# A change to a kernel

A Trainium2 kernel in raw Bass. Each change is traced through the code before it is run; then its result is given, and at the end why.

## The inputs

From the reference program:

~~~python
D_MODEL = 1024
BATCH = 1
SEQ = 512
DEPTH = 4
DEC_BATCH = 1
DEC_SEQ = 64
PAST_LEN = 256
CHUNK = 64
N_MIXERS = 3
N_SB = (DEPTH + 2) // 3
N_CONV = (DEPTH + 1) // 3
N_GLA = DEPTH // 3
SB_HEADS = 16
SB_HEAD_DIM = D_MODEL // SB_HEADS
SB_Q_BLOCK = 128
CONV_WIDTH = 3
GLA_HEADS = 4
GLA_KEY_DIM = D_MODEL // 2
GLA_VALUE_DIM = D_MODEL
GLA_DK = GLA_KEY_DIM // GLA_HEADS
GLA_DV = GLA_VALUE_DIM // GLA_HEADS
GLA_GATE_RANK = 16
GLA_GATE_NORMALIZER = 16.0
GLA_IN_DIM = 2 * GLA_KEY_DIM + 2 * GLA_VALUE_DIM + GLA_GATE_RANK
MLP_HIDDEN = 4 * D_MODEL
NORM_EPS = 1e-6
kernel_name = 'hybrid_stickbreak_shortconv_gla_stream_step'
_drawn_inputs = setup_inputs
def setup_inputs(seed: int = 0) -> dict:
    key = jax.random.key(seed)
    ks = jax.random.split(key, 24)
    f32 = jnp.float32
    def nrm(k, shape, scale=1.0):
        return jax.random.normal(k, shape, f32) * scale
    def w(k, shape, fan_in):
        return jax.random.normal(k, shape, f32) * (fan_in ** -0.5)
    def gain(k, shape):
        return 1.0 + 0.1 * jax.random.normal(k, shape, f32)
    return {
        'x_prompt': nrm(ks[0], (BATCH, SEQ, D_MODEL)),
        'x_sample': nrm(ks[1], (DEC_BATCH, DEC_SEQ, D_MODEL)),
        'cache_sb_k': nrm(ks[2], (N_SB, DEC_BATCH, PAST_LEN, SB_HEADS, SB_HEAD_DIM)),
        'cache_sb_v': nrm(ks[3], (N_SB, DEC_BATCH, PAST_LEN, SB_HEADS, SB_HEAD_DIM)),
        'state_conv': nrm(ks[4], (N_CONV, DEC_BATCH, CONV_WIDTH - 1, D_MODEL)),
        'state_gla': nrm(ks[5], (N_GLA, DEC_BATCH, GLA_HEADS, GLA_DK, GLA_DV), 0.5),
        'norm_mix': gain(ks[6], (DEPTH, D_MODEL)),
        'norm_mlp': gain(ks[7], (DEPTH, D_MODEL)),
        'sb_w_qkv': w(ks[8], (N_SB, D_MODEL, 3 * D_MODEL), D_MODEL),
        'sb_w_o': w(ks[9], (N_SB, D_MODEL, D_MODEL), D_MODEL),
        'conv_w_in': w(ks[10], (N_CONV, D_MODEL, 3 * D_MODEL), D_MODEL),
        'conv_w': w(ks[11], (N_CONV, CONV_WIDTH, D_MODEL), CONV_WIDTH),
        'conv_w_out': w(ks[12], (N_CONV, D_MODEL, D_MODEL), D_MODEL),
        'gla_w_in': w(ks[13], (N_GLA, D_MODEL, GLA_IN_DIM), D_MODEL),
        'gla_w_gk2': w(ks[14], (N_GLA, GLA_GATE_RANK, GLA_KEY_DIM), GLA_GATE_RANK),
        'gla_b_gk': nrm(ks[15], (N_GLA, GLA_KEY_DIM), 0.1),
        'gla_norm': gain(ks[16], (N_GLA, GLA_DV)),
        'gla_w_o': w(ks[17], (N_GLA, GLA_VALUE_DIM, D_MODEL), GLA_VALUE_DIM),
        'mlp_w_up': w(ks[18], (DEPTH, D_MODEL, MLP_HIDDEN), D_MODEL),
        'mlp_w_down': w(ks[19], (DEPTH, MLP_HIDDEN, D_MODEL), MLP_HIDDEN),
        'norm_final': gain(ks[20], (D_MODEL,)),
    }
def setup_inputs(seed=0):
    import zlib
    import numpy as np
    out = dict(_drawn_inputs(seed))
    spreads = {}
    factors = {}
    for name, (base, spread) in spreads.items():
        noise = np.random.default_rng([zlib.crc32(name.encode()), seed]).standard_normal(out[name].shape)
        drawn = base * np.exp(spread * noise) if base else spread * noise
        out[name] = __import__('jax').numpy.asarray(drawn.astype(out[name].dtype))
    for name, factor in factors.items():
        out[name] = (out[name] * factor).astype(out[name].dtype)
    return out
~~~

## The kernel

This version passes the check below. Parts that the changes do not touch are left out, as marked.

~~~python
from contextlib import ExitStack
import concourse.bass as bass
from concourse import mybir
F32 = mybir.dt.float32
F32R = mybir.dt.float32r
BF16 = mybir.dt.bfloat16
U8 = mybir.dt.uint8
ALU = mybir.AluOpType
ACT = mybir.ActivationFunctionType
P = 128
EPS = 1e-6
CLAMP = 2.0 ** 62
MASKED = -1e30
TRI = 8.0
D = 1024
KC = D // P
TP = 512
TS = 64
T = TP + TS
HALF = T // 2
NT = 5
SLAB = 256
HEADS = 16
HD = 64
PAST = 256
IN_SLABS = 3 * D // SLAB
OUT_SLABS = D // SLAB
GROUPS = 4
LAYER_SLABS = IN_SLABS + OUT_SLABS + GROUPS * 2 * OUT_SLABS
SLABS = 4 * LAYER_SLABS
V_MIX, V_MLP, V_FIN, V_CONV, V_BG, V_GN, V_STATE, V_ROWS = 0, 32, 64, 72, 96, 100, 102, 118
ZC = [0, 512, 1024, 1472]
COLS = 1472
GH = 4
GDK, GDV = 128, 256
GT = GH * T
TB_X, TB_VEC, TB_SB0, TB_GV, TB_GK, TB_SB3, TB_Y, TB_END = 0, 9, 10, 34, 44, 49, 73, 83
LEVELS = [0, 32, 16, 8, 4, 2, 1, 64]
def first_slab(layer):
    return layer * LAYER_SLABS
def batches_before(b, parity):
    return (b + 1 - parity) // 2
def trunk(nc, x_prompt, x_sample, cache_sb_k, cache_sb_v, state_conv, state_gla, norm_mix, norm_mlp, sb_w_qkv, sb_w_o,
          conv_w_in, conv_w, conv_w_out, gla_w_in, gla_w_gk2, gla_b_gk, gla_norm, gla_w_o, mlp_w_up, mlp_w_down,
          norm_final, y_prompt, y_sample, sb_k_p, sb_v_p, sb_k_s, sb_v_s, conv_p, conv_s, gla_p, gla_s):
    with ExitStack() as ctx:
        def sb(name, shape, dt):
            return ctx.enter_context(nc.sbuf_tensor(name, shape, dt))
        def sem(name):
            return ctx.enter_context(nc.semaphore(name))
# ... lines 51 to 53 left out
        X = sb("X", [P, KC, T], F32)
        big = sb("big", [P, 3 * KC, T], F32)
        rstd = sb("rstd", [P, T], F32)
        vec = sb("vec", [P, V_ROWS], F32)
        ident = sb("ident", [P, P], F32)
        identb = sb("identb", [P, P], BF16)
        negones = sb("negones", [P, P], F32)
        negtri = sb("negtri", [P, P], F32)
        maskb = sb("maskb", [P, 192], BF16)
        zerob = sb("zerob", [P, TS], BF16)
        mask01 = sb("mask01", [P, 192], F32)
# ... lines 65 to 70 stand in the diff
        wlo = sb("wlo", [P, 2, KC, SLAB], F32R)
        mixs = passing("mixs", [P, 9216], F32)
        ahi = sb("ahi", [P, KC, T], F32R)
        alo = sb("alo", [P, KC, T], F32R)
        stg = passing("stg", [P, 9216], F32)
        rankw = passing("rankw", [P, 2, KC, P], F32R)
        hhi = sb("hhi", [P, KC, T], F32R)
        hlo = sb("hlo", [P, KC, T], F32R)
        bank = [ctx.enter_context(nc.psum_tensor(f"bank{i}", [P, 512], F32)) for i in range(8)]
        def flat(a, b):
            return big[:, a:b, :].rearrange("p c t -> p (c t)")
        relu_t = [big[:, 16, :], big[:, 17, :]]
        sq_h = [big[:, 18, :], big[:, 19, :]]
        sq_x, ssq, ms, lt = (big[:, c, :] for c in (20, 21, 22, 23))
# ... lines 85 to 88 left out
        acc_free = sem("acc_free")
        sq_ready, ssq_add, xg_hi, xg_ready = sem("sq_ready"), sem("ssq_add"), sem("xg_hi"), sem("xg_ready")
        norm_sum, norm_v, norm_a = sem("norm_sum"), sem("norm_v"), sem("norm_a")
        hid_sq, hid_hi, hid_ready = sem("hid_sq"), sem("hid_hi"), sem("hid_ready")
        mix_hi, mix_ready = sem("mix_hi"), sem("mix_ready")
        x_in = [sem(f"x_in{i}") for i in range(NT)]
        vec_in, const_ready, pool_step = sem("vec_in"), sem("const_ready"), sem("pool_step")
        tp_ready, ev_v, ev_a = sem("tp_ready"), sem("ev_v"), sem("ev_a")
# ... lines 97 to 110 left out
        o_mm, o_out, s_mm, s_new, gsum = sem("o_mm"), sem("o_out"), sem("s_mm"), sem("s_new"), sem("gsum")
        stored = sem("stored")
        kv_stored = sem("kv_stored")
        y_ev = sem("y_ev")
        def cols(w):
# ... lines 116 to 129 stand in the diff
        CV = mixs[:, 5120:7168].rearrange("p (j f) -> p j f", j=2)
        CKT = mixs[:, 7168:9216].rearrange("p (c k) -> p c k", c=KC)
        scr = flat(16, 24)
        ebuf = [scr[:, 0:COLS], scr[:, COLS:2 * COLS], e2[:, :]]
        carry = [scr[:, 2 * COLS:2 * COLS + 768], scr[:, 2 * COLS + 768:2 * COLS + 1536]]
        zbank = [bank[0:3], bank[3:6]]
        obank, osbank = bank[6], bank[7]
        U = mixs[:, 0:KC * 580].rearrange("p (c t) -> p c t", c=KC)
# ... lines 138 to 145 left out
        ats = stg[0:TS, 8960:9216].rearrange("p (h t) -> p h t", h=GH)
# ... lines 147 to 149 left out
        KD_t = stg[:, 0:2560].rearrange("p (t f) -> p t f", t=NT)
        SP_ = stg[:, 2560:3584].rearrange("p (h e) -> p h e", h=GH)
        Q, K = flat(0, 4), flat(4, 8)
        QI, KD = flat(16 - 8, 16 - 4), flat(16 - 4, 16)
        O = big[:, 0:KC, :]
        SQ = big[:, 8:16, :]
# ... lines 156 to 161 stand in the diff
            for t in range(NT):
# ... lines 163 to 173 stand in the diff
                load(base + IN_SLABS, mix_out[layer], OUT_SLABS)
                for g in range(GROUPS):
                    b = base + IN_SLABS + OUT_SLABS + 2 * OUT_SLABS * g
                    load(b, cols(mlp_w_up[layer][:, g * D:(g + 1) * D]), OUT_SLABS)
                    load(b + OUT_SLABS, cols(mlp_w_down[layer][g * D:(g + 1) * D, :]), OUT_SLABS)
            sp.wait_ge(kv_stored, 16 * 8)
            sp.wait_ge(stored, 16 * STORES)
# ... lines 181 to 219 stand in the diff
                                  ident[0:TS, 0:TS])
            mm.then_inc(tp_ready, 1)
            pe.wait_ge(vec_in, 16 * VEC_DMAS)
            bank_free(TB_VEC)
            pe.transpose(bank[1][:, 0:V_ROWS], e2[0:V_ROWS, 0:P], ident[0:V_ROWS, 0:V_ROWS]).then_inc(tp_ready, 1)
            def wait_evacuated(b):
                pe.wait_ge(ev_v, batches_before(b, 0))
                pe.wait_ge(ev_a, batches_before(b, 1))
            def to_token_major(b0, src, first_chunk):
                for n in range(10):
                    t, g = n // 2, n % 2
                    b = b0 + n
                    bank_free(b)
                    w = P if t < 4 else TS
                    for c in range(4):
                        mm = pe.transpose(bank[b % 8][0:w, c * P:(c + 1) * P],
                                          src[:, first_chunk + 4 * g + c, t * P:t * P + w], ident[:])
# ... lines 237 to 243 stand in the diff
                    b = b0 + 10 + n
                    bank_free(b)
                    for i in range(4):
                        c, j = 2 * n + i // 2, i % 2
                        mm = pe.transpose(bank[b % 8][:, i * P:(i + 1) * P], CK[:, j, c * P:(c + 1) * P], ident[:])
                    mm.then_inc(tp_ready, 1)
                to_token_major(b0 + 14, big, 8)
                wait_evacuated(b0 + 24)
                first = HEADS * sb_index
# ... lines 253 to 269 left out
                def cumulative(h):
                    z, s, cr = zbank[h % 2], ebuf[h % 3], carry[h % 2]
                    pe.wait_ge(sp_masked, first + h + 1)
                    acc = lambda b, lo, hi, w, m: pe.matmul(z[b][:, lo:hi], w, m, start=False, stop=False,
# ... lines 274 to 281 left out
                    acc(2, 256, 448, identb[:], maskb[:]).then_inc(r_ready, 1)
                    pe.wait_ge(carried, first + h + 1)
                    acc(1, 128, 512, negones[:], cr[:, 384:768]).then_inc(r_ready, 1)
                    acc(0, 128, 512, negones[:], cr[:, 0:384]).then_inc(r_ready, 1)
                def weighted_values(h):
                    p, r, a = h // 2, HD * (h % 2), ebuf[h % 3]
                    hc = slice(h * HD, (h + 1) * HD)
                    pe.wait_ge(a_ready, 3 * (first + h) + 3)
# ... lines 290 to 301 left out
                    av(osbank, 0, TS, VT[0:TS, 4, hc], a[0:TS, 1408:1472], False, True).then_inc(av_done, 1)
# ... lines 303 to 310 left out
            def linear_attention(layer):
                pe.wait_ge(rank_lo, 1)
                for k in range(KC):
                    for w, a in ((0, ahi), (0, alo), (1, ahi)):
                        for h in range(2):
# ... lines 316 to 322 stand in the diff
                    for h in range(2):
                        mm = pe.matmul(bank[2 * c + h][:, 0:HALF], wgk[:, c * P:(c + 1) * P],
                                       gkl[:, h * HALF:(h + 1) * HALF], start=True, stop=True)
                    mm.then_inc(gk_mm, 1)
                pe.wait_ge(gv, 4)
                to_token_major(TB_GV, big, 8)
                wait_evacuated(TB_GV + 10)
                n = 0
                for li, half in enumerate(LEVELS):
# ... lines 332 to 337 left out
                    for h in range(GH + (half != 64)):
# ... lines 339 to 341 left out
                        if h < GH:
                            for t in range(4):
                                cs = slice(h * T + t * P, h * T + (t + 1) * P)
                                mm = pe.matmul(b[:, t * P:(t + 1) * P], ks[:, cs], qs[:, cs], start=True, stop=True)
                        else:
                            for g in range(GH):
                                cs = slice(g * T + TP, (g + 1) * T)
                                mm = pe.matmul(b[0:TS, g * TS:(g + 1) * TS], ks[:, cs], qs[:, cs], start=True, stop=True)
                        mm.then_inc(gl_mm, 1)
# ... lines 351 to 353 left out
                for t in range(NT):
# ... lines 355 to 357 left out
                    for h in range(GH):
                        mm = pe.transpose(bank[b % 8][0:w, h * P:(h + 1) * P], KD[:, h * T + t * P:h * T + t * P + w],
                                          ident[:])
                    mm.then_inc(tp_ready, 1)
                wait_evacuated(TB_GK + 5)
                pe.wait_ge(gs_in, 16)
                for t in range(NT):
# ... lines 365 to 373 left out
                    for h in range(GH):
                        for j in range(2):
# ... lines 376 to 382 left out
                            mm = pe.matmul(out, VT[0:w, t, h * GDV + j * P:h * GDV + (j + 1) * P], a,
                                           start=(t == 0), stop=True)
                    mm.then_inc(o_mm, 1)
                    for h in range(GH):
                        mm = pe.matmul(bs[h // 2][:, (h % 2) * GDV:(h % 2 + 1) * GDV], KD_t[0:w, t, h * P:(h + 1) * P],
                                       VT[0:w, t, h * GDV:(h + 1) * GDV], start=True, stop=True)
                    mm.then_inc(s_mm, 1)
                pe.wait_ge(o_out, NT)
                pe.wait_ge(s_new, 4 * NT)
                pe.wait_ge(ga, GA_SQ)
                for h in range(GH):
                    for half in range(2):
                        for j in range(2):
                            mm = pe.matmul(bank[2 * h + half][:, 0:HALF], negones[:],
                                           SQ[:, 2 * h + j, half * HALF:(half + 1) * HALF], start=(j == 0), stop=(j == 1))
# ... lines 398 to 449 stand in the diff
                act.wait_ge(norm_a, 2 * i + 1)
                act.activation(rstd[:], lt, ACT.Exp, scale=-0.5).then_inc(norm_a, 1)
            def nothing(s, m):
                pass
            def evacuate(b, dst, src):
                act.wait_ge(tp_ready, b + 1)
                act.activation(dst, src, ACT.Copy).then_inc(ev_a, 1)
            for c in range(1, KC, 2):
                evacuate(c, X[:, c, 0:TP], bank[c][:, :])
# ... lines 459 to 469 stand in the diff
                    if b % 2:
                        t, g = n // 2, n % 2
                        w = P if t < 4 else TS
                        evacuate(b, dst[0:w, t, g * 512:(g + 1) * 512], bank[b % 8][0:w, :])
            def stick_breaking(layer, sb_index):
                b0 = TB_SB0 if sb_index == 0 else TB_SB3
                token_major(b0, VT)
# ... lines 477 to 481 left out
                act.wait_ge(ev_v, batches_before(b0 + 24, 0))
                act.wait_ge(ev_a, batches_before(b0 + 24, 1))
                first = HEADS * sb_index
                def soft(h):
# ... lines 486 to 489 left out
                    for b in range(3):
                        act.wait_ge(z_ready, 3 * H + b + 1)
                        act.activation(e[:, ZC[b]:ZC[b + 1]], z[b][:, 0:ZC[b + 1] - ZC[b]], ACT.Exp,
                                       scale=1 / TRI).then_inc(e_ready, 1)
                    act.wait_ge(clamped, H + 1)
                    act.activation(e, e, ACT.Ln, bias=1.0).then_inc(l_ready, 1)
                def weights(h):
# ... lines 497 to 499 left out
                    for n, b in enumerate((2, 1, 0)):
                        act.wait_ge(r_ready, 3 * H + (1, 2, 3)[n])
                        act.activation(e[:, ZC[b]:ZC[b + 1]], z[b][:, 0:ZC[b + 1] - ZC[b]], ACT.Exp,
                                       scale=1 / TRI).then_inc(a_ready, 1)
                def output(p):
                    act.wait_ge(av_done, first + 2 * p + 2)
# ... lines 506 to 522 left out
            def linear_attention(layer):
# ... lines 524 to 534 left out
                act.wait_ge(ev_a, batches_before(TB_GV + 10, 1))
# ... lines 536 to 541 left out
                for li, half in enumerate(LEVELS):
                    if half:
                        act.wait_ge(lv_d, li)
                        d = d3[:, :, 0:TP] if half == 64 else dt_
                        act.activation(d, d, ACT.Exp, scale=1 / 16).then_inc(lv_e, 1)
# ... lines 547 to 551 left out
                for t in range(NT):
                    act.wait_ge(o_mm, t + 1)
                    bo = bank[0:2] if t % 2 == 0 else bank[4:6]
                    if t < 4:
                        for g in range(2):
                            mm = act.activation(O[:, 4 * g:4 * g + 4, t * P:(t + 1) * P],
                                                bo[g][:, :].rearrange("p (c t) -> p c t", c=4), ACT.Copy)
                    else:
                        mm = act.activation(O[:, :, TP:T], bo[0][:, :].rearrange("p (c t) -> p c t", c=8), ACT.Copy)
                    mm.then_inc(o_out, 1)
                act.wait_ge(o_out, NT)
# ... lines 563 to 565 left out
                step(RG, Cs, ACT.Ln)
                act.wait_ge(ga, GA_SQ + 1)
                step(RG, RG, ACT.Exp, scale=-0.5)
                act.wait_ge(gsum, GH)
                step(SQ[:, :, :], G[:, :, :], ACT.Exp, scale=-1.0)
                act.wait_ge(stored, 16 * 6)
                for c in range(KC):
                    act.wait_ge(g_ready, KC + c + 1)
# ... lines 574 to 623 stand in the diff
                dve.scalar_tensor_tensor(at(alo, j), at(X, j), g, at(ahi, j).bitcast(F32), ALU.mult,
                                         ALU.subtract).then_inc(xg_ready, 1)
            def refine(y, mean, tmp, done, before):
                dve.tensor_tensor(tmp, y, y, ALU.mult).then_inc(done, 1)
                dve.wait_ge(done, before + 1)
                dve.tensor_tensor(tmp, tmp, mean, ALU.mult).then_inc(done, 1)
                dve.wait_ge(done, before + 2)
                dve.tensor_scalar(tmp, tmp, -0.5, 1.5, ALU.mult, ALU.add).then_inc(done, 1)
                dve.wait_ge(done, before + 3)
                dve.tensor_tensor(y, y, tmp, ALU.mult).then_inc(done, 1)
# ... lines 634 to 640 stand in the diff
                refine(rstd[:], ms, lt, norm_v, 5 * i + 1)
                dve.wait_ge(norm_v, 5 * i + 5)
            def evacuate(b, dst, src):
                dve.wait_ge(tp_ready, b + 1)
                dve.tensor_copy(dst, src).then_inc(ev_v, 1)
            def token_major(b0, dst):
                for n in range(10):
                    b = b0 + n
                    if b % 2 == 0:
                        t, g = n // 2, n % 2
                        w = P if t < 4 else TS
                        evacuate(b, dst[0:w, t, g * 512:(g + 1) * 512], bank[b % 8][0:w, :])
# ... lines 653 to 666 stand in the diff
                b0 = TB_SB0 if sb_index == 0 else TB_SB3
                token_major(b0, VT)
                for n in range(4):
                    b = b0 + 10 + n
                    if b % 2 == 0:
                        evacuate(b, CKT[:, 2 * n:2 * n + 2, :].rearrange("p c k -> p (c k)"), bank[b % 8][:, :])
                token_major(b0 + 14, KT)
                first = HEADS * sb_index
                def softplus(h):
# ... lines 676 to 680 left out
                    for b in range(3):
                        cs = slice(ZC[b], ZC[b + 1])
                        ins = dve.scalar_tensor_tensor(e[:, cs], z[b][:, 0:ZC[b + 1] - ZC[b]], 1 / TRI, e[:, cs],
                                                       ALU.mult, ALU.max)
                    ins.then_inc(sp_ready, 1)
# ... lines 686 to 697 left out
            def convolution(layer):
                for c in range(KC):
# ... lines 700 to 704 left out
                    dve.tensor_scalar(y, U[:, c, 0:578], w[0], None, ALU.mult).then_inc(y_ready, 1)
# ... lines 706 to 714 left out
            def linear_attention(layer):
# ... lines 716 to 719 left out
                for h in range(2):
                    hs = slice(h * HALF, (h + 1) * HALF)
                    ins = dve.tensor_tensor(gkl[:, hs], bank[6 + h][0:16, 0:HALF], rstd[0:16, hs], ALU.mult)
# ... lines 723 to 791 left out
                for t in range(NT):
# ... lines 793 to 796 left out
                    for h in range(GH):
# ... lines 798 to 800 left out
                        else:
                            s = SP_ if t < 4 else SS
                            dve.scalar_tensor_tensor(s[:, h, :], s[:, h, :], dec[:, h, t:t + 1], src, ALU.mult,
                                                     ALU.add).then_inc(s_new, 1)
                for h in range(GH):
                    dve.wait_ge(gsum, h + 1)
                    for half in range(2):
                        ins = dve.tensor_scalar(Cs3[:, h, half * HALF:(half + 1) * HALF], bank[2 * h + half][:, 0:HALF],
                                                -1 / (TRI * GDV), EPS, ALU.mult, ALU.add)
                    ins.then_inc(gv, 1)
# ... lines 811 to 814 left out
                dve.tensor_scalar(SQ[:, :, :], SQ[:, :, :], 1.0, None, ALU.add).then_inc(gv, 1)
                dve.wait_ge(gv, GV_MS + 5)
                dve.reciprocal(SQ[:, :, :], SQ[:, :, :]).then_inc(gv, 1)
                for c in range(KC):
                    w = vec[:, V_GN + c % 2:V_GN + c % 2 + 1]
                    dve.scalar_tensor_tensor(O[:, c, :], O[:, c, :], w, RG3[:, c // 2, :], ALU.mult,
                                             ALU.mult).then_inc(gv, 1)
                    if c:
                        lo_part(layer, c - 1, O[:, c - 1, :])
# ... lines 824 to 830 stand in the diff
                    convolution(layer)
# ... lines 832 to 875 stand in the diff
            for src, n in ((norm_mix.rearrange("l (c p) -> (l c) p", p=P), 32),
                           (norm_mlp.rearrange("l (c p) -> (l c) p", p=P), 32),
                           (norm_final.rearrange("(c p) -> c p", p=P), 8),
                           (conv_w[0].rearrange("i (c p) -> (i c) p", p=P), 24),
                           (gla_b_gk[0].rearrange("(c p) -> c p", p=P), 4),
# ... lines 881 to 888 left out
            def made(ins):
                ins.then_inc(pool_step, 1)
# ... lines 891 to 895 left out
            pool.memset(negones[:], -TRI).then_inc(const_ready, 1)
# ... lines 897 to 904 left out
            pool.tensor_scalar(maskb[:], mask01[:], 1.0, -MASKED, ALU.subtract, ALU.mult).then_inc(const_ready, 1)
            pool.wait_ge(const_ready, 5)
            pool.tensor_copy(identb[:], ident[:]).then_inc(const_ready, 1)
            def at(t, j):
                return t[:, j, :] if isinstance(j, int) else t[:, bass.ds(j, 1), :]
            def add_squares(i):
                pool.memset(ssq, 0.0).then_inc(ssq_add, 1)
                with pool.Fori(0, KC) as j:
                    pool.wait_ge(ssq_add, 9 * i + 1 + j)
# ... lines 914 to 927 left out
            def stick_breaking(layer, sb_index):
                first = HEADS * sb_index
                b0 = TB_SB0 if sb_index == 0 else TB_SB3
                pool.wait_ge(chunk_done, 2 * (first_slab(layer) + IN_SLABS) + 3)
                pool.dma_start(CV, cache_sb_v[sb_index, 0].rearrange("(j p) h d -> p j (h d)", p=P)).then_inc(cv_in, 16)
                pool.wait_ge(ev_v, batches_before(b0 + 24, 0))
                pool.wait_ge(ev_a, batches_before(b0 + 24, 1))
                for src, d_p, d_s in ((KT, sb_k_p, sb_k_s), (VT, sb_v_p, sb_v_s)):
                    pool.dma_start(d_p[sb_index, 0].rearrange("(t p) h d -> p t (h d)", p=P),
                                   src[:, 0:4, :]).then_inc(kv_stored, 16)
                    pool.dma_start(d_s[sb_index, 0].rearrange("p h d -> p (h d)"), src[0:TS, 4, :]).then_inc(kv_stored, 16)
                for h in range(HEADS):
# ... lines 940 to 946 left out
                    pool.tensor_tensor(s[:, 1280:1472], s[:, 1280:1472], mask01[:], ALU.mult).then_inc(sp_masked, 1)
                    pool.wait_ge(sp_masked, H + 1)
                    made(pool.tensor_tensor(cr[:, 512:640], s[:, 1152:1280], s[:, 1280:1408], ALU.add))
                    pool.tensor_copy(cr[:, 384:512], s[:, 1024:1152])
                    pool.tensor_tensor(cr[:, 640:704], s[:, 960:1024], s[:, 1408:1472], ALU.add)
                    made(pool.tensor_copy(cr[:, 704:768], s[:, 1408:1472]))
                    pool.tensor_copy(cr[:, 0:128], s[:, 512:640])
                    pool.tensor_tensor(cr[:, 128:384], s[:, 640:896], cr[:, 384:640], ALU.add).then_inc(carried, 1)
            def convolution(layer):
                pool.wait_ge(chunk_done, 2 * (first_slab(layer) + IN_SLABS) + 3)
# ... lines 957 to 963 stand in the diff
                    if c >= 2:
                        pool.wait_ge(mix_ready, 8 * layer + c - 1)
                    pool.tensor_tensor(g[:, 0:TP], y[:, 0:TP], big[:, c, 0:TP], ALU.mult)
                    pool.tensor_tensor(g[:, TP:T], y[:, 514:578], big[:, c, TP:T], ALU.mult).then_inc(g_ready, 1)
                for c in range(KC):
                    pool.tensor_tensor(U[:, c, 2:514], big[:, 8 + c, 0:TP], big[:, 16 + c, 0:TP], ALU.mult)
                    pool.tensor_tensor(U[:, c, 516:580], big[:, 8 + c, TP:T], big[:, 16 + c, TP:T],
                                       ALU.mult).then_inc(u_ready, 1)
# ... lines 972 to 974 left out
                pool.wait_ge(u_ready, KC)
# ... lines 976 to 979 left out
            def linear_attention(layer):
                pool.wait_ge(gv, 10)
                pool.wait_ge(ev_v, batches_before(TB_GV + 10, 0))
                pool.wait_ge(ev_a, batches_before(TB_GV + 10, 1))
                for h in range(GH):
                    kd = KD[:, h * T:(h + 1) * T]
                    for t in range(NT):
                        lo, hi = t * P, min((t + 1) * P, T)
                        last = Cs3[:, h, hi - 1:hi].to_broadcast([P, hi - lo])
                        ins = pool.tensor_tensor(kd[:, lo:hi], Cs3[:, h, lo:hi], last, ALU.subtract)
                ins.then_inc(gp, 1)
                pool.wait_ge(ga, 4)
                pool.wait_ge(gv, 11)
                pool.tensor_tensor(QI, Q, QI, ALU.mult).then_inc(gp, 1)
                pool.tensor_tensor(KD, K, KD, ALU.mult).then_inc(gp, 1)
# ... lines 995 to 1069 left out
~~~

## The check

Each version is built for the chip and then run in the instruction-level simulator with its race detector on. The run must end, and the outputs must be finite and agree with the reference within bounds. A version can fail by a data race, a semaphore race, a deadlock, NaN or inf, wrong values, a read of memory that it has not written, or a refusal by the build. The simulator fills memory that was never written with NaN and refuses most reads of bytes that still belong to an earlier tile. The race detector takes semaphore waits and drains, with what follows from them, as order. Queue order serves between TensorE's matmuls and transposes, except in the row-tile case below; on another engine it does not order a compute instruction's write after an earlier compute instruction's read, whatever the distance. It also counts as data races, when nothing orders them, two engines on one PSUM bank and 32-partition quadrant, reads included; two matmuls from different row tiles of one tiling mode into one bank and quadrant; and two Pool instructions in which different Q7 cores both read or both write the same 16 partitions, the cores being counted from each operand's start partition. A wait on an engine's compute instruction covers its earlier compute instructions. Most reads of SBUF or PSUM bytes last written under another tensor's name are refused, padding included.

## Change 1, to the kernel above

~~~diff
--- before.py
+++ after.py
@@ -65,6 +65,7 @@
         lmask = sb("lmask", [P, 8, P], U8)
         rank_raw = sb("rank_raw", [P, KC, 16], F32)
         dec = sb("dec", [P, GH, NT], F32)
+        rt, rt_m, rt_l = (sb(n, [P, NT], F32) for n in ("rt", "rt_m", "rt_l"))
         e2 = sb("e2", [P, COLS], F32)
         raw = sb("raw", [P, 2, KC, SLAB], F32)
         whi = sb("whi", [P, 2, KC, SLAB], F32R)
@@ -116,14 +117,13 @@
             return w.rearrange("(k p) c -> p k c", p=P)
         mix_in = [cols(sb_w_qkv[0]), cols(conv_w_in[0]), cols(gla_w_in[0]), cols(sb_w_qkv[1])]
         mix_out = [cols(sb_w_o[0]), cols(conv_w_out[0]), cols(gla_w_o[0]), cols(sb_w_o[1])]
-        def slabs(eng, count, body, unroll=False):
-            if unroll:
-                for s in range(count):
-                    body(s, s % 2)
-            else:
-                with eng.Fori(0, count // 2) as i:
+        def slabs(eng, count, body, peeled=0):
+            for s in range(peeled):
+                body(s, s % 2)
+            if peeled < count:
+                with eng.Fori(0, (count - peeled) // 2) as i:
                     for u in range(2):
-                        body(2 * i + u, u)
+                        body(2 * i + (peeled + u), u)
         KT = stg[:, 0:5120].rearrange("p (t f) -> p t f", t=NT)
         CK = stg[:, 5120:7168].rearrange("p (j f) -> p j f", j=2)
         VT = mixs[:, 0:5120].rearrange("p (t f) -> p t f", t=NT)
@@ -156,6 +156,8 @@
         RG, rtmp = mixs[:, 0:GT], mixs[:, GT:2 * GT]
         RG3 = RG.rearrange("p (h t) -> p h t", h=GH)
         G = big[:, 16:24, :]
+        def peel(count, norm, last):
+            return count if last else 2 if norm is not None else 0
         block = ctx.enter_context(nc.Block())
         @block.sync
         def _(sp):
@@ -163,11 +165,11 @@
                 src = x_prompt[0, t * P:(t + 1) * P, :] if t < 4 else x_sample[0]
                 n = P if t < 4 else TS
                 sp.dma_start(flat(0, 9)[0:n, t * D:(t + 1) * D], src).then_inc(x_in[t], 16)
-            def load(base, w, count, unroll=False):
+            def load(base, w, count):
                 def body(s, u):
                     sp.wait_ge(w_lo, base + s + 1)
                     sp.dma_start(raw[:, u], w[:, :, bass.ds(s * SLAB, SLAB)]).then_inc(slab_in[u], 16)
-                slabs(sp, count, body, unroll)
+                slabs(sp, count, body)
             for layer in range(4):
                 base = first_slab(layer)
                 load(base, mix_in[layer], IN_SLABS)
@@ -181,39 +183,46 @@
         @block.tensor
         def _(pe):
             pe.sem_inc(chunk_done, 3)
-            def project(base, a_hi, a_lo, ready, ready_base, count, unroll=False):
+            def project(base, a_hi, a_lo, ready, ready_base, count, norm=None, unroll=False):
                 def body(s, u):
                     pe.wait_ge(w_lo, base + s + 3)
                     for m in range(2):
+                        acc = bank[4 * u + 2 * m:4 * u + 2 * m + 2]
                         pe.wait_ge(acc_free, 2 * (base + s) + m + 1)
+                        if norm is not None and isinstance(s, int) and (s, m) == (1, 1):
+                            pe.wait_ge(norm_v, 5 * norm + 1)
                         for k in range(KC):
                             if m == 0:
                                 pe.wait_ge(ready, ready_base + k + 1)
                             for w, a in ((whi, a_hi), (whi, a_lo), (wlo, a_hi)):
                                 for h in range(2):
-                                    mm = pe.matmul(bank[2 * m + h][:, 0:HALF], w[:, u, k, m * P:(m + 1) * P],
+                                    mm = pe.matmul(acc[h][:, 0:HALF], w[:, u, k, m * P:(m + 1) * P],
                                                    a[:, k, h * HALF:(h + 1) * HALF],
                                                    start=(k == 0 and w is whi and a is a_hi),
                                                    stop=(k == KC - 1 and w is wlo))
                         mm.then_inc(chunk_done, 1)
-                slabs(pe, count, body, unroll)
+                        if norm is not None and isinstance(s, int) and (s, m) == (0, 0):
+                            pe.wait_ge(acc_free, 2 * base + 4)
+                            sum_squares(norm)
+                slabs(pe, count, body, 2 if norm is not None else count if unroll else 0)
             def sum_squares(i):
                 pe.wait_ge(ssq_add, 9 * (i + 1))
                 for h in range(2):
-                    mm = pe.matmul(bank[4 + h][:, 0:HALF], negones[:], ssq[:, h * HALF:(h + 1) * HALF],
+                    mm = pe.matmul(bank[6 + h][:, 0:HALF], negones[:], ssq[:, h * HALF:(h + 1) * HALF],
                                    start=True, stop=True)
                 mm.then_inc(norm_sum, 1)
             def bank_free(b):
                 if b >= 8:
                     pe.wait_ge(ev_a if b % 2 else ev_v, (b - 8) // 2 + 1)
             pe.wait_ge(const_ready, CONSTS)
-            for t in range(NT):
+            x0 = flat(0, 9)
+            for t in range(4):
                 pe.wait_ge(x_in[t], 16)
-            x0 = flat(0, 9)
-            for c in range(KC):
-                for t in range(4):
+                for c in range(KC):
                     mm = pe.transpose(bank[c][:, t * P:(t + 1) * P], x0[:, t * D + c * P:t * D + (c + 1) * P], ident[:])
-                mm.then_inc(tp_ready, 1)
+                    if t == 3:
+                        mm.then_inc(tp_ready, 1)
+            pe.wait_ge(x_in[4], 16)
             bank_free(TB_X + 8)
             for c in range(KC):
                 mm = pe.transpose(bank[0][:, c * TS:(c + 1) * TS], x0[0:TS, 4 * D + c * P:4 * D + (c + 1) * P],
@@ -237,7 +246,7 @@
                     mm.then_inc(tp_ready, 1)
             def stick_breaking(layer, sb_index):
                 b0 = TB_SB0 if sb_index == 0 else TB_SB3
-                pe.wait_ge(acc_free, 2 * (first_slab(layer) + IN_SLABS) + 2)
+                pe.wait_ge(acc_free, 2 * (first_slab(layer) + IN_SLABS) + 4)
                 to_token_major(b0, big, 16)
                 pe.wait_ge(ck_in, 16 * (sb_index + 1))
                 for n in range(4):
@@ -316,7 +325,7 @@
                             mm = pe.matmul(bank[6 + h][:, 0:HALF], rankw[:, w, k, :], a[:, k, h * HALF:(h + 1) * HALF],
                                            start=(k == 0 and w == 0 and a is ahi), stop=(k == KC - 1 and w == 1))
                 mm.then_inc(rank_mm, 1)
-                pe.wait_ge(acc_free, 2 * (first_slab(layer) + IN_SLABS) + 2)
+                pe.wait_ge(acc_free, 2 * (first_slab(layer) + IN_SLABS) + 4)
                 pe.wait_ge(gkl_ready, 1)
                 pe.wait_ge(wgk_in, 16)
                 for c in range(GH):
@@ -398,52 +407,58 @@
                     mm.then_inc(gsum, 1)
             for layer in range(4):
                 base = first_slab(layer)
-                sum_squares(2 * layer)
-                project(base, ahi, alo, xg_ready, 16 * layer, IN_SLABS)
+                project(base, ahi, alo, xg_ready, 16 * layer, IN_SLABS, norm=2 * layer)
                 if layer in (0, 3):
                     stick_breaking(layer, layer // 3)
                 elif layer == 2:
                     linear_attention(layer)
                 project(base + IN_SLABS, hhi, hlo, mix_ready, 8 * layer, OUT_SLABS)
-                sum_squares(2 * layer + 1)
                 for g in range(GROUPS):
                     b = base + IN_SLABS + OUT_SLABS + 2 * OUT_SLABS * g
-                    project(b, ahi, alo, xg_ready, 16 * layer + 8, OUT_SLABS)
+                    project(b, ahi, alo, xg_ready, 16 * layer + 8, OUT_SLABS, norm=2 * layer + 1 if g == 0 else None)
                     project(b + OUT_SLABS, hhi, hlo, hid_ready, 8 * (GROUPS * layer + g), OUT_SLABS)
-            sum_squares(8)
-            pe.wait_ge(acc_free, 2 * SLABS + 2)
-            pe.wait_ge(norm_v, 5 * 9)
+            pe.wait_ge(acc_free, 2 * SLABS + 4)
+            pe.wait_ge(ssq_add, 9 * 9)
+            for t in range(NT):
+                w = P if t < 4 else TS
+                mm = pe.matmul(bank[0][0:w, t:t + 1], ssq[:, t * P:t * P + w], negones[:, 0:1], start=True, stop=True)
+            mm.then_inc(norm_sum, 1)
             pe.wait_ge(y_ev, 8)
+            pe.wait_ge(norm_v, 5 * 8 + 1)
             to_token_major(TB_Y, big, 0)
         @block.scalar
         def _(act):
+            act.preload_act_table_set("natural_log_exp_and_others")
             def split_next(base, s, u, half):
                 n = base + s + 1
                 act.wait_ge(slab_in[1 - u], 16 * (base // 2 + half + u) + 16)
                 act.wait_ge(chunk_done, 2 * n + 1)
                 act.activation(whi[:, 1 - u], raw[:, 1 - u], ACT.Copy).then_inc(w_hi, 1)
-            def run(base, count, epilogue, last=False):
-                if last:
-                    for s in range(count):
-                        if s + 1 < count:
-                            split_next(base, s, s % 2, s // 2)
+            def run(base, count, epilogue, norm=None, last=False):
+                def body(s, u):
+                    if isinstance(s, int):
+                        if not (last and s == count - 1):
+                            split_next(base, s, u, s // 2)
+                        if s == 0 and norm is not None:
+                            inverse_root(norm)
                         for m in range(2):
                             epilogue(s, m)
-                else:
-                    with act.Fori(0, count // 2) as i:
+                for s in range(peel(count, norm, last)):
+                    body(s, s % 2)
+                if peel(count, norm, last) < count:
+                    first = peel(count, norm, last)
+                    with act.Fori(0, (count - first) // 2) as i:
                         for u in range(2):
-                            split_next(base, 2 * i + u, u, i)
+                            split_next(base, 2 * i + (first + u), u, i + first // 2)
                             for m in range(2):
-                                epilogue(2 * i + u, m)
-            def normed(i, j, gain):
-                act.wait_ge(ssq_add, 9 * i + j + 1)
-                act.activation(sq_x, X[:, bass.ds(j, 1), :] if not isinstance(j, int) else X[:, j, :],
-                               ACT.Square).then_inc(sq_ready, 1)
-                if gain is not None:
-                    xj = X[:, bass.ds(j, 1), :] if not isinstance(j, int) else X[:, j, :]
-                    gj = vec[:, bass.ds(gain + j, 1)] if not isinstance(j, int) else vec[:, gain + j:gain + j + 1]
-                    aj = ahi[:, bass.ds(j, 1), :] if not isinstance(j, int) else ahi[:, j, :]
-                    act.activation(aj, xj, ACT.Copy, scale=gj).then_inc(xg_hi, 1)
+                                epilogue(2 * i + (first + u), m)
+            def at(t, j):
+                return t[:, j, :] if isinstance(j, int) else t[:, bass.ds(j, 1), :]
+            def gained(i, j, gain):
+                g = vec[:, gain + j:gain + j + 1] if isinstance(j, int) else vec[:, bass.ds(gain + j, 1)]
+                act.activation(at(ahi, j), at(X, j), ACT.Copy, scale=g).then_inc(xg_hi, 1)
+            def squared(i, j):
+                act.activation(sq_x, at(X, j), ACT.Square).then_inc(sq_ready, 1)
             def inverse_root(i):
                 act.wait_ge(norm_v, 5 * i + 1)
                 act.activation(lt, ms, ACT.Ln).then_inc(norm_a, 1)
@@ -459,11 +474,13 @@
             evacuate(TB_VEC, vec[:], bank[1][:, 0:V_ROWS])
             act.wait_ge(ev_v, 5)
             act.wait_ge(ev_a, 5)
-            for j in range(KC):
-                normed(0, j, V_MIX)
-            inverse_root(0)
             act.wait_ge(slab_in[0], 16)
             act.activation(whi[:, 0], raw[:, 0], ACT.Copy).then_inc(w_hi, 1)
+            for j in range(KC):
+                gained(0, j, V_MIX)
+            for j in range(KC):
+                act.wait_ge(ssq_add, j + 1)
+                squared(0, j)
             def token_major(b0, dst):
                 for n in range(10):
                     b = b0 + n
@@ -574,50 +591,65 @@
                     act.activation(hhi[:, c, :], O[:, c, :], ACT.Copy).then_inc(mix_hi, 1)
             for layer in range(4):
                 base = first_slab(layer)
-                run(base, IN_SLABS, nothing)
+                run(base, IN_SLABS, nothing, norm=2 * layer)
                 (stick_breaking if layer in (0, 3) else convolution if layer == 1 else linear_attention)(
                     *((layer, layer // 3) if layer in (0, 3) else (layer,)))
                 def residual(b, i, gain):
                     def epilogue(s, m):
-                        act.wait_ge(acc_free, 2 * (b + s) + m + 3)
-                        normed(i, 2 * s + m, gain)
+                        act.wait_ge(ssq_add, 9 * i + 2 * s + m + 1)
+                        act.wait_ge(acc_free, 2 * (b + s) + m + 5)
+                        if gain is not None:
+                            gained(i, 2 * s + m, gain)
+                        squared(i, 2 * s + m)
                     return epilogue
                 def hidden(b, g):
                     def epilogue(s, m):
-                        act.wait_ge(acc_free, 2 * (b + s) + m + 3)
+                        act.wait_ge(acc_free, 2 * (b + s) + m + 5)
                         c = 2 * s + m
                         act.activation(sq_h[m], relu_t[m], ACT.Square).then_inc(hid_sq, 1)
-                        act.activation(hhi[:, bass.ds(c, 1), :], relu_t[m], ACT.Square).then_inc(hid_hi, 1)
+                        act.activation(at(hhi, c), relu_t[m], ACT.Square).then_inc(hid_hi, 1)
                     return epilogue
                 b = base + IN_SLABS
                 run(b, OUT_SLABS, residual(b, 2 * layer + 1, V_MLP + 8 * layer))
-                inverse_root(2 * layer + 1)
                 for g in range(GROUPS):
                     b = base + IN_SLABS + OUT_SLABS + 2 * OUT_SLABS * g
-                    run(b, OUT_SLABS, hidden(b, g))
+                    run(b, OUT_SLABS, hidden(b, g), norm=2 * layer + 1 if g == 0 else None)
                     last = g == GROUPS - 1
                     gain = V_MIX + 8 * (layer + 1) if layer < 3 else None
                     b += OUT_SLABS
-                    run(b, OUT_SLABS, residual(b, 2 * layer + 2, gain) if last else nothing, last and layer == 3)
-                inverse_root(2 * layer + 2)
-            token_major(TB_Y, VT)
+                    run(b, OUT_SLABS, residual(b, 2 * layer + 2, gain) if last else nothing, last=last and layer == 3)
+            act.wait_ge(norm_v, 5 * 8 + 1)
+            act.activation(rt_l[:], rt_m[:], ACT.Ln).then_inc(norm_a, 1)
+            act.wait_ge(norm_a, 2 * 8 + 1)
+            act.activation(rt[:], rt_l[:], ACT.Exp, scale=-0.5).then_inc(norm_a, 1)
+            act.wait_ge(norm_v, 5 * 8 + 5)
+            for n in range(1, 10, 2):
+                t, g = n // 2, n % 2
+                w = P if t < 4 else TS
+                act.wait_ge(tp_ready, TB_Y + n + 1)
+                act.activation(VT[0:w, t, g * 512:(g + 1) * 512], bank[(TB_Y + n) % 8][0:w, :], ACT.Copy,
+                               scale=rt[0:w, t:t + 1]).then_inc(ev_a, 1)
         @block.vector
         def _(dve):
             dve.sem_inc(w_lo, 2)
-            dve.sem_inc(acc_free, 2)
+            dve.sem_inc(acc_free, 4)
             def split(n, u):
                 dve.wait_ge(w_hi, n + 1)
                 dve.tensor_tensor(wlo[:, u], raw[:, u], whi[:, u].bitcast(F32), ALU.subtract).then_inc(w_lo, 1)
-            def run(base, count, epilogue, last=False):
+            def run(base, count, epilogue, norm=None, last=False):
                 def body(s, u):
                     if not (last and s == count - 1):
                         split(base + s + 1, 1 - u)
+                    if norm is not None and isinstance(s, int) and s == 0:
+                        inverse_root(norm)
                     for m in range(2):
                         dve.wait_ge(chunk_done, 2 * (base + s) + m + 4)
-                        epilogue(s, m)
-                slabs(dve, count, body, last)
+                        epilogue(s, u, m)
+                slabs(dve, count, body, peel(count, norm, last))
             def at(t, j):
                 return t[:, j, :] if isinstance(j, int) else t[:, bass.ds(j, 1), :]
+            def part(t, j, cols_):
+                return t[:, j, cols_] if isinstance(j, int) else t[:, bass.ds(j, 1), cols_]
             def normed(i, j, gain):
                 dve.wait_ge(xg_hi, 8 * i + j + 1)
                 g = vec[:, gain + j:gain + j + 1] if isinstance(j, int) else vec[:, bass.ds(gain + j, 1)]
@@ -634,7 +666,7 @@
             def inverse_root(i):
                 dve.wait_ge(norm_sum, i + 1)
                 for h in range(2):
-                    ins = dve.tensor_scalar(ms[:, h * HALF:(h + 1) * HALF], bank[4 + h][:, 0:HALF], -1 / (TRI * D), EPS,
+                    ins = dve.tensor_scalar(ms[:, h * HALF:(h + 1) * HALF], bank[6 + h][:, 0:HALF], -1 / (TRI * D), EPS,
                                             ALU.mult, ALU.add)
                 ins.then_inc(norm_v, 1)
                 dve.wait_ge(norm_a, 2 * i + 2)
@@ -653,14 +685,13 @@
             for c in range(0, KC, 2):
                 evacuate(c, X[:, c, 0:TP], bank[c][:, :])
             evacuate(8, X[:, :, TP:T], bank[0][:, :].rearrange("p (c t) -> p c t", c=KC))
+            split(0, 0)
             for j in range(KC):
                 normed(0, j, V_MIX)
-            inverse_root(0)
-            split(0, 0)
-            def project_out(s, m):
+            def project_out(s, u, m):
                 for h in range(2):
                     hs = slice(h * HALF, (h + 1) * HALF)
-                    ins = dve.tensor_tensor(big[:, bass.ds(2 * s + m, 1), hs], bank[2 * m + h][:, 0:HALF], rstd[:, hs],
+                    ins = dve.tensor_tensor(part(big, 2 * s + m, hs), bank[4 * u + 2 * m + h][:, 0:HALF], rstd[:, hs],
                                             ALU.mult)
                 ins.then_inc(acc_free, 1)
             def stick_breaking(layer, sb_index):
@@ -824,7 +855,7 @@
                 lo_part(layer, KC - 1, O[:, KC - 1, :])
             for layer in range(4):
                 base = first_slab(layer)
-                run(base, IN_SLABS, project_out)
+                run(base, IN_SLABS, project_out, norm=2 * layer)
                 if layer in (0, 3):
                     stick_breaking(layer, layer // 3)
                 elif layer == 1:
@@ -832,44 +863,57 @@
                 else:
                     linear_attention(layer)
                 def residual(b, i, gain):
-                    def epilogue(s, m):
+                    def epilogue(s, u, m):
                         j = 2 * s + m
                         for h in range(2):
                             hs = slice(h * HALF, (h + 1) * HALF)
-                            xj = X[:, bass.ds(j, 1), hs] if not isinstance(j, int) else X[:, j, hs]
-                            ins = dve.tensor_tensor(xj, bank[2 * m + h][:, 0:HALF], xj, ALU.add)
+                            ins = dve.tensor_tensor(part(X, j, hs), bank[4 * u + 2 * m + h][:, 0:HALF], part(X, j, hs),
+                                                    ALU.add)
                         ins.then_inc(acc_free, 1)
-                        if gain is not None:
+                        if gain == V_FIN:
+                            dve.wait_ge(acc_free, 2 * (b + s) + m + 5)
+                            dve.tensor_scalar(at(big, j), at(X, j), vec[:, gain + j:gain + j + 1], None,
+                                              ALU.mult).then_inc(y_ev, 1)
+                        elif gain is not None:
                             normed(i, j, gain)
                     return epilogue
                 def hidden(b, g):
-                    def epilogue(s, m):
+                    def epilogue(s, u, m):
                         c = 2 * s + m
                         n = 8 * (GROUPS * layer + g)
                         for h in range(2):
                             hs = slice(h * HALF, (h + 1) * HALF)
-                            ins = dve.scalar_tensor_tensor(relu_t[m][:, hs], bank[2 * m + h][:, 0:HALF], 0.0, rstd[:, hs],
+                            ins = dve.scalar_tensor_tensor(relu_t[m][:, hs], bank[4 * u + 2 * m + h][:, 0:HALF], 0.0, rstd[:, hs],
                                                            ALU.max, ALU.mult)
                         ins.then_inc(acc_free, 1)
                         dve.wait_ge(hid_hi, n + c + 1)
-                        dve.tensor_tensor(hlo[:, bass.ds(c, 1), :], sq_h[m], hhi[:, bass.ds(c, 1), :].bitcast(F32),
+                        dve.tensor_tensor(at(hlo, c), sq_h[m], at(hhi, c).bitcast(F32),
                                           ALU.subtract).then_inc(hid_ready, 1)
                     return epilogue
                 b = base + IN_SLABS
                 run(b, OUT_SLABS, residual(b, 2 * layer + 1, V_MLP + 8 * layer))
-                inverse_root(2 * layer + 1)
                 for g in range(GROUPS):
                     b = base + IN_SLABS + OUT_SLABS + 2 * OUT_SLABS * g
-                    run(b, OUT_SLABS, hidden(b, g))
+                    run(b, OUT_SLABS, hidden(b, g), norm=2 * layer + 1 if g == 0 else None)
                     b += OUT_SLABS
                     last = g == GROUPS - 1
-                    gain = V_MIX + 8 * (layer + 1) if last and layer < 3 else None
-                    run(b, OUT_SLABS, residual(b, 2 * layer + 2, gain), last and layer == 3)
-                inverse_root(2 * layer + 2)
-            for c in range(KC):
-                dve.scalar_tensor_tensor(big[:, c, :], X[:, c, :], vec[:, V_FIN + c:V_FIN + c + 1], rstd[:], ALU.mult,
-                                         ALU.mult).then_inc(y_ev, 1)
-            token_major(TB_Y, VT)
+                    gain = None if not last else V_MIX + 8 * (layer + 1) if layer < 3 else V_FIN
+                    run(b, OUT_SLABS, residual(b, 2 * layer + 2, gain), last=last and layer == 3)
+            dve.wait_ge(norm_sum, 9)
+            dve.memset(rt_m[:], 1.0).then_inc(y_ev, 1)
+            dve.wait_ge(y_ev, 9)
+            dve.tensor_scalar(rt_m[:, 0:4], bank[0][:, 0:4], -1 / (TRI * D), EPS, ALU.mult, ALU.add)
+            dve.tensor_scalar(rt_m[0:TS, 4:5], bank[0][0:TS, 4:5], -1 / (TRI * D), EPS, ALU.mult,
+                              ALU.add).then_inc(norm_v, 1)
+            dve.wait_ge(norm_a, 2 * 8 + 2)
+            refine(rt[:], rt_m[:], rt_l[:], norm_v, 5 * 8 + 1)
+            dve.wait_ge(norm_v, 5 * 8 + 5)
+            for n in range(0, 10, 2):
+                t, g = n // 2, n % 2
+                w = P if t < 4 else TS
+                dve.wait_ge(tp_ready, TB_Y + n + 1)
+                dve.tensor_scalar(VT[0:w, t, g * 512:(g + 1) * 512], bank[(TB_Y + n) % 8][0:w, :], rt[0:w, t:t + 1],
+                                  None, ALU.mult).then_inc(ev_v, 1)
         @block.gpsimd
         def _(pool):
             row = 0
@@ -957,7 +1001,7 @@
                 pool.memset(U[:, :, 0:2], 0.0)
                 made(pool.tensor_copy(U[:, :, 514:516],
                                       vec[:, V_STATE:V_STATE + 16].rearrange("p (i c) -> p c i", i=2)))
-                pool.wait_ge(acc_free, 2 * (first_slab(layer) + IN_SLABS) + 2)
+                pool.wait_ge(acc_free, 2 * (first_slab(layer) + IN_SLABS) + 4)
                 def gate(c):
                     g, y = Gt[c % 2], Y[c % 2]
                     pool.wait_ge(y_ready, 3 * c + 3)
~~~

### Trace

1. Hunks in order:
   - `rt, rt_m, rt_l`, three new [128, 5] fp32 SBUF tensors.
   - `slabs` takes a peel count; `peel` helper; `load` loses `unroll`.
   - PE `project` uses banks `4*u + 2*m` and +1, and runs `sum_squares` after chunk (0,0) into banks 6/7.
   - First transposes loop over t outside c; mixer waits on `acc_free` go from +2 to +4.
   - PE tail puts column sums into `bank[0]`.
   - ACT: table preload, peeled `run`, `gained`/`squared` split, startup order, scaled final evacuation.
   - DVE: `acc_free` seeded 4, `inverse_root` inside `run`, bank 6/7 read, `V_FIN` written into `big`, new tail.
   - Pool convolution wait +4.

2. Accumulator ring. Let n = 2(base+s)+m. PE waits `acc_free` ≥ n+1 and the seed is 4, so chunk n needs n-3 evacuations, that is chunk n-4 out. Since `LAYER_SLABS` = 12+4+32 = 48, every base is even and n mod 4 = 2u+m selects banks 0/1, 2/3, 4/5, 6/7, reused every four chunks. First trip n=0 waits 1; n=4 waits 5; n=383 waits 384. DVE reads after `chunk_done` ≥ n+4 against a seed of 3. ACT waits n+5, which is chunk n out. The counts agree.

3. Can the sums collide with chunk banks? After chunk (0,0) PE waits `acc_free` ≥ 2*base+4, so every earlier chunk is out, including the last user of banks 6/7. Chunks (0,1) and (1,0) use banks 2/3 and 4/5. Chunk (1,1) uses 6/7 and waits `norm_v` ≥ 5*norm+1, raised by DVE's second `ms` half. The sums are therefore read first.

4. Is there a cycle? DVE runs `split(base+1)`, then `inverse_root`, waiting for `norm_sum`. PE needs only `w_lo` for slab base, `xg_ready`, `ssq_add` and old evacuations to get there. ACT issues `split_next` (n = base+1 needs `chunk_done` 2*base+3, hence slab base-1 finished), then waits `norm_v`. `squared` for all eight j precedes that on ACT. No engine waits on something behind itself.

5. Scratch in `big`: `sq_x`, `ssq`, `ms`, `lt` are chunks 20 to 23, and `project_out` writes chunks 0 to 23. It starts only after `inverse_root`, whose `norm_sum` wait follows PE's read of `ssq` and whose `norm_a` and final `norm_v` waits cover ACT and DVE. `rstd` is rewritten by ACT after `norm_v`, behind all earlier DVE reads. The callers of `add_squares` are left out; the wait before the next `memset(ssq)` is not visible.

6. Peeled indices. For a norm phase of 12 slabs: s=0,1 peeled, then i=0..4 with s = 2i+2+u, ending at 11. ACT `split_next` gets half = i+1, so u=0, i=0 asks for 16*(base/2+1)+16, the right load count for slab base+3. For 4 slabs one loop trip covers s=2,3. The last phase peels all four, so j is an integer for `vec[:, gain + j:...]`.

7. `gained` and `squared`. ACT waits `ssq_add` ≥ 9i+j+1 before touching `ahi`, then chunk j's evacuation. Pool has consumed square j-1 by then, so `sq_x` is free. At startup `gained` follows `ev_v` 5 and `ev_a` 5, so X and `vec` are written. DVE's `split(0,0)` waits `w_hi` 1, which ACT now raises before `gained`. This order is consistent.

8. Mixer entry. Stick-breaking waits for all chunks (+4) before any transpose. Linear attention's rank matmuls write `bank[6 + h]` after only `pe.wait_ge(rank_lo, 1)`, and the +4 wait comes later. The last input chunk (s=11, m=1) now sits in banks 6/7, which earlier was not so. Can DVE still be reading them? That turns on which engine raises `rank_lo`. The lines that raise it are left out. If it is DVE's work at the head of its `linear_attention`, it follows the last `project_out` on that queue, and a wait on it covers those reads; four lines are left out there, directly before DVE's evacuation of banks 6/7. Pool's `linear_attention` opens with `gv` waits, so it is not Pool there. No printed line shows a race, and no printed line excludes it.

9. Mixer exit. The output projection writes banks 4 to 7 in slab 1, after slab 0 has waited all eight `mix_ready` counts. The banks the mixer used are evacuated by then, since the mixer results pass through ACT and DVE first.

10. First transposes. Each t<4 waits its own `x_in`; `tp_ready` rises for c=0..7 at t=3. Each transpose overwrites its own columns, so another start flag in the bank does no harm: the Trainium skill's page on PSUM says `first_mm` clears bits, not data. The t=4 batch waits `x_in[4]` and bank 0's evacuation.

11. Tail. PE waits `acc_free` 2*SLABS+4 and `ssq_add` 81, then writes five columns of bank 0; t=4 uses 64 partitions. DVE waits `norm_sum` 9, memsets all of `rt_m`, waits `y_ev` 9, then fills the columns. Rows 64 to 127 of column 4 hold 1.0, so Ln and Exp read written data. `norm_v` goes 41, then 45 after `refine`; `norm_a` goes 17, 18. ACT reads `rt` after 45.

12. Is bank 0 reused too soon? PE waits `norm_v` 41 before `to_token_major(TB_Y, ...)`; b=73..82 uses bank 0 at b=80. `y_ev` 8 comes only from the eight `V_FIN` writes, the ninth being later on the same engine. `ev_v` and `ev_a` totals stay five each. Scaling by `rt[0:w, t:t+1]` after transposition is the per-token factor, equal to the old `rstd` product.

13. Space. The always-held tensors sum to 136232 bytes per partition: 18432, 55296, 2304, 472, 512, 256, 512, 512, 384, 128, 768, 1024, 512, 80, 5888 and three of 16384. `ahi`, `alo`, `hhi`, `hlo` add 73728, giving 209960; the passing tensors match the sizes of those pairs, but their definition is left out. With 60 bytes more it is 210020, under about 208 KiB.

14. Legality. The new matmul has fp32 operands in SBUF, 128 rows, one column out to PSUM. The preload names a set holding exp and ln, which the Trainium skill's page on activation tables lists; the call's form is not checkable here.

15. Weighing. Counts, banks and values close. The riskiest new access is the rank matmul into banks 6/7, which rests on `pe.wait_ge(rank_lo, 1)` covering DVE's last evacuation. The layout points to that, so a pass is forecast, with a data race as the main alternative.

Verdict before the run: it passes the check (chance of passing: 75 in 100).

### Result

The version failed with a data race.

~~~text
PsumBankConflict: PSUM bank conflict (core 0): PE WRITE(bank1) and the earlier DVE READ(bank1) both use PSUM bank 1, partitions 0-31, and nothing orders them: the earlier instruction is DVE instruction #1579 and engine PE is only synchronized with DVE instructions through #1578.
Prior Instruction I-23323 : DVE TensorScalarPtr wait:S[tp_ready]>=74 out=[dt.float32@mixs_set:[[9216, 128], [1, 512]]] in=[dt.float32@bank1_set:[[512, 128], [1, 512]], dt.float32@rt_set:[[5, 128], [1, 1]]] op0=AluOpType.mult reverse0=False op1=AluOpType.bypass reverse1=False apply_transpose=False is_tensor_scalar_addr=False is_scalar_tensor_tensor=False is_tensor_tensor_scan=False negate_second_output=False  update:S[ev_v]++1
Current Instruction I-14405 :  PE Matmult wait:S[ev_a]>=37 out=[dt.float32@bank1_set:[[512, 64], [1, 128]]] in=[dt.float32@ident_set:[[128, 128], [1, 128]], dt.float32@big_set+512:[[13824, 128], [1, 64]]] start_tensor_calc=True stop_tensor_calc=True is_transpose=True tile_size=(128, 64) tile_position=(0, 0) 
~~~

## Trying a fix

The PE matmult with wait `ev_a` >= 37 is batch b=81: `bank_free(81)` gives (81-8)//2+1 = 37 on `ev_a`, since 81 is odd. It reuses `bank1` from b=73, whose evacuation is DVE instruction #1579, waiting `tp_ready` >= 74 and raising `ev_v`. `TB_Y` is 73, so b=TB_Y+n is odd when n is even. The removed `token_major` chose by b; the change's tail loops choose by n, giving DVE batches 73, 75, ..., 81 and ACT batches 74, ..., 82. The 37th `ev_a` then comes from b=74 in bank 2 and says nothing of bank 1. Step 12 checked only the totals. A repair can give odd b to ACT and even b to DVE. Both loops carry the slip. Swapping their starts keeps `bank_free` and `batches_before` as they stand.

~~~diff
--- before.py
+++ after.py
@@ -624,5 +624,5 @@
             act.activation(rt[:], rt_l[:], ACT.Exp, scale=-0.5).then_inc(norm_a, 1)
             act.wait_ge(norm_v, 5 * 8 + 5)
-            for n in range(1, 10, 2):
+            for n in range(0, 10, 2):
                 t, g = n // 2, n % 2
                 w = P if t < 4 else TS
@@ -909,5 +909,5 @@
             refine(rt[:], rt_m[:], rt_l[:], norm_v, 5 * 8 + 1)
             dve.wait_ge(norm_v, 5 * 8 + 5)
-            for n in range(0, 10, 2):
+            for n in range(1, 10, 2):
                 t, g = n // 2, n % 2
                 w = P if t < 4 else TS
~~~

ACT then evacuates b=73, 75, 77, 79, 81 and DVE b=74 to 82, even. The 37th `ev_a` is b=73, so b=81 waits for the right read of bank 1; b=82 waits `ev_v` 38, which is b=74. Both engines wait `norm_v` 45 before reading `rt`, and totals stay five each. No space or deadlock is added. The final stores are left out, but the old parity likely suits their waits. A value fault after the stop remains possible. Chance of passing: 90 in 100.

The patched version passed the check.

The pass confirms that evacuation by the parity of b removes the fault; it was not run on a chip. This is a cure: it adds no wait and gives up nothing of the change. The two swapped starts were tested only together. "Step 12 checked only the totals" is false: it also checked bank 0 at b=80. The forecast's word on the final stores was a guess at left-out lines, and the pass agrees with it.

## Why change 1 failed

The rule is the check's: two engines on one PSUM bank and quadrant need order. Before the change, `b % 2` in `token_major` kept it. Batch 82's own wait was wrong too: DVE's count from batch 73 meets it, though ACT reads batch 74. It did not race, since PE had already waited for `ev_a` ≥ 37 at batch 81, and that count is ACT's read of batch 74. Only batch 81 had no wait that covered its bank's last reader.

On a chip (not run) an overlap would do harm: the Trainium skill's PSUM page gives `PSUM_COLLISION` and wrong data. Whether they overlap depends on timing.

The trace in hindsight. Step 12 went wrong. It asked only about bank 0 at b=80 and for the rest relied on "`ev_v` and `ev_a` totals stay five each". Totals do not show which engine empties which bank. It never set `bank_free` beside the new loops for b=81, where it would have shown the race. Step 15's "Counts, banks and values close" rested on that. The printed code was enough to find it.

Batch 80 closes as stated: its own wait, `ev_v` ≥ 37, was met before the tail and covers batch 72, and the `norm_v` 41 wait covers DVE's read of the column sums in bank 0. The suspicion in step 8 over banks 6/7 is not borne out: the patched version leaves those lines alone and passes.

Step 13's byte sums are right, but "the passing tensors match the sizes of those pairs" passes over `rankw`, 8192 bytes, which matches no pair. The build accepted the space.

To carry over. When a shared evacuation helper is replaced by loops written out for two engines, work out for every batch, with the real base offset, which engine now reads the bank and whether the next writer's wait, or an earlier wait on the writer's queue, covers that read. Equal totals per semaphore do not show which engine empties which bank.
